# A change to a kernel

A Trainium2 kernel in raw Bass. Each change is traced through the code before it is run; then its result is given, and at the end why.

## The inputs

From the reference program:

~~~python
D_MODEL = 1024
BATCH = 1
SEQ = 256
DEPTH = 2
HEAD_DIM = 64
N_Q_HEADS = 8
N_KV_HEADS = 2
GQA_GROUP = N_Q_HEADS // N_KV_HEADS
ATTN_WIDTH = N_Q_HEADS * HEAD_DIM
KV_WIDTH = N_KV_HEADS * HEAD_DIM
QKV_COLS = ATTN_WIDTH + 2 * KV_WIDTH
CONV_WIDTH = D_MODEL - ATTN_WIDTH
IN_COLS = QKV_COLS + 3 * CONV_WIDTH
D_FF = 2752
BLOCK = 128
WINDOW = 128
N_BUCKETS = 32
MAX_DISTANCE = 128
GRID_W = 64
ROPE_THETA = 10000.0
SHORT_K = 3
HYENA_EMB = 33
HYENA_FILTER_WIDTH = 64
HYENA_MIN_DECAY = math.log(1e-2) / 0.3
HYENA_MAX_DECAY = math.log(1e-2) / 1.5
EPS = 1e-6
NEG_INF = -1e30
N_EVEN = (DEPTH + 1) // 2
N_ODD = DEPTH // 2
DEPTH_2 = 1
MEM_LEN = 256
LRU_WIDTH = 512
LRU_BLOCKS = 8
LRU_BLOCK = LRU_WIDTH // LRU_BLOCKS
CONV_WIDTH_2 = 4
LRU_C = 8.0
MLA_HEADS = 8
QK_NOPE = 64
QK_ROPE = 32
QK_HEAD = QK_NOPE + QK_ROPE
V_DIM = 64
Q_LORA = 256
KV_LORA = 128
MLA_WIDTH = MLA_HEADS * V_DIM
Q_BLOCK = 128
MIX_WIDTH = LRU_WIDTH + MLA_WIDTH
OFF_Y = LRU_WIDTH
MEM_HEADS = 4
def setup_inputs(seed=0):
    out = dict(first_inputs(seed))
    for name, value in second_inputs(seed + 1).items():
        if name != "x":
            out[name + "_2"] = value
    return out
def setup_inputs(seed=0):
    import zlib
    import numpy as np
    out = dict(_drawn_inputs(seed))
    spreads = {}
    factors = {'rel_table': 3.23,
     'norm_g': 3.282,
     'a_qk_g': 8.0,
     'a_sink': 8.0,
     'b_conv_b': 7.248,
     'c_qk_g': 8.0,
     'd_conv_b': 4.168,
     'd_f_b1': 4.389,
     'd_f_b2': 4.673,
     'd_f_b3': 3.906,
     'd_f_freq': 7.364,
     'lru_b_a_2': 64.0,
     'lru_b_i_2': 64.0,
     'q_a_norm_2': 2.679,
     'mla_q_norm_2': 3.827,
     'mla_k_norm_2': 2.885,
     'mem_attn_norm_2': 8.0,
     'mem_norm_2': 8.0,
     'mem_q_norm_2': 8.0,
     'mem_k_norm_2': 8.0,
     'ffn_conv_b_2': 64.0,
     'lru_conv_b_2': 3.65,
     'lru_out_norm_2': 4.334,
     'mla_out_norm_2': 4.944,
     'ffn_norm_2': 8.0}
    for name, (base, spread) in spreads.items():
        noise = np.random.default_rng([zlib.crc32(name.encode()), seed]).standard_normal(out[name].shape)
        drawn = base * np.exp(spread * noise) if base else spread * noise
        out[name] = __import__('jax').numpy.asarray(drawn.astype(out[name].dtype))
    for name, factor in factors.items():
        out[name] = (out[name] * factor).astype(out[name].dtype)
    return out
~~~

## The kernel

This version passes the check below. Parts that the changes do not touch are left out, as marked.

~~~python
import math
import numpy as np
import concourse.bass as bass
from concourse import mybir
ACT = mybir.ActivationFunctionType
ALU = mybir.AluOpType
AXX = mybir.AxisListType.X
F32 = mybir.dt.float32
F32R = mybir.dt.float32r
I32 = mybir.dt.int32
P = 128
S = 256
# ... lines 13 to 15 left out
NFF = 22
UNIT = 8 * P
ITEM = 3 * UNIT
MOD_ROWS = ITEM // D
# ... lines 20 to 33 left out
    at, out = 0, {}
# ... lines 35 to 108 left out
ITEMS, UNITS = stream_plan()
WEIGHTS = [name for name, _ in ITEMS if name[0] not in ("mod", "lru")]
PLACE = {name: i for i, name in enumerate(WEIGHTS)}
COLS = dict(ITEMS)
ITEM_AT = {name: i for i, (name, _) in enumerate(ITEMS)}
UNIT_AT = {name: i for i, (name, _, _) in enumerate(UNITS)}
WIN0_ORDER = list(range(7)) + [k + c for c in range(4) for k in (11, 15, 7)]
WIN1_ORDER = list(range(7)) + [k + c for c in range(4) for k in (11, 15)] + list(range(7, 11))
# ... lines 117 to 124 stand in the diff
    def sem(self, family):
        if family not in self.sems:
            self.sems[family] = self.nc.alloc_semaphore(family)
        return self.sems[family]
    def mark(self, family, *key, n=1):
        self.now[family] = self.now.get(family, 0) + n
        assert (family, key) not in self.found, (family, key)
        self.found[family, key] = self.now[family]
        return self.sem(family), n
    def at(self, family, *key):
        if self.known is not None:
            return self.sem(family), self.known[family, key]
        return self.sem(family), 1
def build(nc, stream, param_d, const_d, bias_d, filter_d, x_d, mem_d, pos_d, c_d, out_d, known):
    sig = Signals(nc, known)
    mark, at = sig.mark, sig.at
    def sb(name, cols, dt=F32):
        return nc.alloc_sbuf_tensor(name, [P, cols], dt)
# ... lines 143 to 148 left out
    X = chunks("X", KD)
# ... lines 150 to 156 left out
    PR = sb("PR", NPROJ * PW)[:, :].rearrange("p (c t) -> p c t", t=PW)
    pr_flat = PR.rearrange("p c t -> p (c t)")
    scr = sb("scr", 2 * ITEM)
    knorm, cond = sb("knorm", 8), sb("cond", D)
    modv = sb("modv", 144)
    adav = sb("adav", 2 * 3 * 16)[:, :].rearrange("p (i k c) -> p i k c", k=2, c=8)
# ... lines 163 to 172 stand in the diff
    mrope = chunks("mrope", 2)
    rel_line_d = nc.dram_tensor("rel_line", [8, 512], F32)
    bank = [nc.alloc_psum_tensor(f"bank{b}", [P, 512], F32)[:, :] for b in range(8)]
    def halves(name):
        return (MH, ML) if name in ("a", "wout0", "c", "wout1", "wmk") else (XH, XL)
    mod_slots = [scr[:, 0:ITEM], scr[:, ITEM:2 * ITEM], pr_flat[:, 0:ITEM], att[:, :], kf_mix[:, 0:ITEM],
                 ring[:, (RING - 1) * ITEM:RING * ITEM]]
    rel = scr[:, ITEM:2 * ITEM].rearrange("p (h m) -> p h m", m=384)
    sc = scr[:, 0:1024].rearrange("p (a q k) -> p a q k", a=2, q=2)
# ... lines 182 to 185 left out
    def prm(name, i=0, n=1, rows=P):
        a = PARAM[name][0] + i
        return par[0:rows, a:a + n]
# ... lines 189 to 198 left out
    ident = cst("ident")
# ... lines 200 to 213 left out
        last = {}
# ... lines 215 to 229 left out
    def raw(u):
        _, item, col = UNITS[u]
        return slot(item)[:, col:col + UNIT]
    def part(which, u, k, m=P):
# ... lines 234 to 282 left out
    q_neg = {a: rates[:, 16:16 + 2 * n].rearrange("p (t h) -> p h t", t=2) for a, n in (("m", 8), ("e", 4))}
    q_eps = rates[:, 32:34]
    kr = tmp[64:96, 0, :]
    HEADS = {
# ... lines 287 to 297 left out
    def gqa_head(h):
        lo = HD * (h % 2)
        return dict(q=PR[lo:lo + HD, h // 2, body], k=PR[lo:lo + HD, 4 + h // 4, body],
                    v=[V[:, t, HD * (h // 4):HD * (h // 4) + HD] for t in range(2)])
    def mla_head(h):
        return dict(q=q96[h], k=k96[h], v=[V[:, t, 64 * h:64 * h + 64] for t in range(2)])
    def mem_head(h):
        return dict(q=PR[:, h, body], k=MK[h], v=[MV[:, t, P * h:P * h + P] for t in range(2)])
    ATT = {
# ... lines 307 to 314 stand in the diff
        banks = ATT[a].get("banks", (0, 1, 2, 3))
        return banks[c % len(banks)]
    def turn_bank(a, h):
        banks = ATT[a].get("turn", (6, 7))
        return banks[h % len(banks)]
    PROJ = {name: dict(n=n, kc=KD, per=1) for name, n in
            (("win0", 19), ("win1", 19), ("win2", 12), ("wout0", 8), ("wout1", 8), ("wout2", 8), ("wmk", 4), ("wmq", 4))}
# ... lines 322 to 353 left out
    ZT = scr[:, 2048:3072].rearrange("p (t c) -> p t c", t=2)
    Y = scr[:, 3072:5120].rearrange("p (a f c) -> p a f c", a=2, f=2)
    YT = scr[:, 5120:5632]
    h_dec = scr[:, 3264:5312].rearrange("p (a t c) -> p a t c", a=2, t=2)
# ... lines 358 to 364 stand in the diff
           dict(X=scr4(16), R=scr4(20), I=kf4(1), A=kf4(0))]
    gel = PR[:, 4:8, body]
# ... lines 367 to 369 left out
    def first_unit(name):
        return UNIT_AT[name, 0]
# ... lines 372 to 382 left out
    with nc.Block() as block:
        @block.sync
        def _(sp):
# ... lines 386 to 388 left out
            for name, n in ITEMS:
# ... lines 390 to 402 left out
                elif name[0] == "lru":
                    sp.wait_ge(*at("mod_read", 2 * MOD_ITEMS - 1))
                    sp.dma_start(att[:, 0:n], stream[ITEM_AT[name], :, 0:n]).then_inc(*mark("lru_landed", n=16))
# ... lines 406 to 430 left out
                if name == ("ffn", 2, 1):
                    sp.wait_ge(*at("mod_read", MODS_OF[2][0] - 1))
                    sp.dma_start(scr[:, 0:N_FILTER], filter_d).then_inc(*mark("filter_in", n=16))
# ... lines 434 to 441 left out
        def _(pe):
            reader = {}
            def take(b, *who):
                if b in reader:
                    pe.wait_ge(*at(*reader[b]))
                reader[b] = who
# ... lines 448 to 459 left out
            def norm_follows(k):
                def between(j):
# ... lines 462 to 464 left out
                return between
# ... lines 466 to 468 left out
            def ffn(f):
                key = ("sub", f // 2, 2 * (f % 2)) if f < 4 else "ffn2"
# ... lines 471 to 477 stand in the diff
                        o = b[:, a * S:(a + 1) * S]
# ... lines 479 to 636 left out
            def rope(k):
                cos, sin, swap, r = ROPES[k]
                for i, j in enumerate(ROPE_ORDER[k]):
                    b = SWAP_BANK[k][i % len(SWAP_BANK[k])]
                    take(b, "turned_sin", k, j)
# ... lines 642 to 644 left out
            def attention(a, waits, fill=lambda h, k: None, lead=lambda: None):
                A = ATT[a]
# ... lines 647 to 657 stand in the diff
                    per = P // A["dv"]
                    c, lo = h // per, A["dv"] * (h % per)
                    if h % per == 0:
                        take(att_bank(a, c), *att_read(a, c))
                    pe.wait_ge(*at("turned", a, h))
                    for u in range(2):
# ... lines 664 to 671 stand in the diff
                    pe.wait_ge(*at("probs", a, h))
# ... lines 673 to 683 stand in the diff
                    fill(h, 2)
                attend(n - 1)
# ... lines 686 to 724 left out
            def win1_and_attention():
# ... lines 726 to 746 left out
                attention("c", lambda h: [("rotated", "c", h // 2), ("rotated", "c", 4 + h // 4)], fill=fill,
                          lead=lambda: unit("win1", passes, 14))
# ... lines 749 to 856 left out
            def win2_and_attention():
# ... lines 858 to 881 left out
                def lead():
                    unit("wmk", memory, 0)
                    unit("wmk", memory, 1)
# ... lines 885 to 897 left out
            proj("wout2", *[lambda k, f=f: (f, "lru", k) if k < 4 else (f, "mla", k - 4) for f in ("norm_high", "norm_low")],
                 between=norm_follows("memx"), groups=((0, 1, 2, 3), (4, 5, 6, 7)))
# ... lines 900 to 914 left out
        def _(act):
            rstd_read, hstd_read = [], []
            sq_read, cursor = [], [0, 0]
            def split_to(last):
                while cursor[0] <= min(last, len(UNITS) - 1):
                    u = cursor[0]
                    act.wait_ge(*landed(UNITS[u][1]))
                    if u >= PARTS:
                        act.wait_ge(*at(*unit_used(u - PARTS)))
                    act.activation(part_all(WH, u), raw(u), ACT.Copy).then_inc(*mark("high", u))
                    cursor[0] += 1
            def load_table(func):
                act.activation(small[:, 24:25], prm("eps"), func).then_inc(*mark("table", cursor[1]))
# ... lines 928 to 962 left out
            def norm(k, waits, ahead=-1):
# ... lines 964 to 966 left out
                split_to(ahead)
# ... lines 968 to 970 left out
            def ffn(f):
                split_to(up_units(f, 0)[1])
# ... lines 973 to 987 stand in the diff
                    split_to(up_units(f, c)[1] + PARTS)
# ... lines 989 to 996 left out
            def start_step(c):
# ... lines 998 to 1002 left out
                if c == 14:
                    act.wait_ge(*at("lam_abs"))
                    act.activation(rates[:, 0:8], rates[:, 32:40], ACT.Exp, scale=-1.0).then_inc(*mark("lam_exp"))
            def filter_step(c):
# ... lines 1007 to 1019 left out
                if c == 16:
                    act.wait_ge(*at("knorm_sum"))
                    act.activation(knorm[:, 4:8], bank[6][:, 0:4], ACT.Sqrt, bias=prm("eps")).then_inc(*mark("knorm_root"))
                if 17 <= c < 21:
                    a, f = (c - 17) // 2, (c - 17) % 2
                    act.wait_ge(*at("spectrum_sum", a, f))
                    act.activation(KF[:, a, f, :], bank[6 + f], ACT.Copy).then_inc(*mark("spectrum", a, f))
            def copies(name, dst, ahead=PARTS - 1, between=lambda j: None):
# ... lines 1028 to 1030 left out
                for j in range(n):
                    if j % 2 == 0:
                        act.wait_ge(*at("product", name, j))
                        act.activation(dst(j), src_of(name, j), ACT.Copy).then_inc(*mark("act_copied", name, j))
                    split_to(min(u0 + j + PARTS, u0 + n - 1 + ahead))
                    between(j)
            def win1_copies():
                u0 = first_unit("win1")
                split_to(u0)
                for j in range(7):
                    act.wait_ge(*at("product", "win1", j))
                    act.activation(proj_dst("win1", j), src_of("win1", j), ACT.Copy).then_inc(*mark("act_copied", "win1", j))
# ... lines 1043 to 1052 left out
            def middle_tap(j):
                i = WIN1_ORDER[j] - 7
                act.wait_ge(*at("product", "win1", j))
                act.activation(short_dst(j), src_of("win1", j), ACT.Identity, bias=prm("dconv_b", i),
                               scale=prm("dconv_w", 12 + i)).then_inc(*mark("middle_tap", j))
            def win1_with_head(h):
# ... lines 1059 to 1066 left out
                if h == 3:
                    for c in range(4):
                        act.activation(VH[:, c, :], X1[:, c, :], ACT.Copy, scale=prm("skip", c)).then_inc(*mark("skipped", c))
# ... lines 1070 to 1083 left out
            def win0_copy(j):
                act.wait_ge(*at("product", "win0", j))
                act.activation(proj_dst("win0", j), src_of("win0", j), ACT.Copy).then_inc(*mark("act_copied", "win0", j))
# ... lines 1087 to 1097 left out
            def splits_and_norm(name, n, k):
# ... lines 1099 to 1102 left out
                def between(j):
# ... lines 1104 to 1111 left out
            def head_squares(k, waits):
                N = HEADS[k]
                for w in waits:
                    act.wait_ge(*at(*w))
                for w in sq_read[-1:]:
                    act.wait_ge(*at(*w))
                sq_read.append(("head_sum", k))
                for j, s in enumerate(N["src"]):
                    last = act.activation(head_sq(k, j), s, ACT.Square)
                last.then_inc(*mark("head_squared", k))
            def head_root(k):
# ... lines 1123 to 1128 left out
                act.activation(hstd[o:o + 16, :], bank[HEADS[k].get("stat", 6)][o:o + 16, 0:S], ACT.Sqrt, bias=par[o:o + 16, a:a + 1],
                               scale=1.0 / HEADS[k]["width"]).then_inc(*mark("head_root", k))
# ... lines 1131 to 1149 stand in the diff
                    if h % per == per - 1:
                        c = h // per
# ... lines 1152 to 1161 stand in the diff
                    act.activation(pt[:, h % 2, :, :], bank[turn_bank(a, h)].rearrange("p (u q) -> p u q", u=2), ACT.Copy)\
                        .then_inc(*mark("turned", a, h))
                    between(h)
                    if h > 0:
                        leave(h - 1)
                leave(n - 1)
# ... lines 1168 to 1186 left out
            act.wait_ge(*at("stat_sum", "mem"))
            act.activation(norm_rstd("mem"), norm_stat("mem"), ACT.Sqrt, bias=prm("eps"), scale=1.0 / D).then_inc(*mark("stat_root", "mem"))
            def gates(d):
                for g in range(2):
                    for c in range(4):
                        act.wait_ge(*at("lru_product", d, g, c))
                        act.activation(LRU[d]["R" if g == 0 else "I"][:, c, :], bank[c][:, 0:S], ACT.Sigmoid,
                                       bias=prm("l_ba" if g == 0 else "l_bi", 4 * d + c)).then_inc(*mark("lru_gate", d, g, c))
            def rated(func, d, c, o, what):
                act.activation(o, LRU[d]["R"][:, c, :], func, scale=rates[:, 40 + 4 * d + c:41 + 4 * d + c]).then_inc(*mark(what, d, c))
            def evict(j):
                act.wait_ge(*at("product", "win2", j))
                src, c = src_of("win2", j), j - 4
                done = mark("act_copied", "win2", j)
                if j < 2:
                    act.activation(lat[:, j, :], src, ACT.Square).then_inc(*mark("cq_squared", j))
                    act.activation(proj_dst("win2", j), src, ACT.Copy, scale=prm("qa_norm", j)).then_inc(*done)
# ... lines 1204 to 1208 left out
                else:
                    act.activation(proj_dst("win2", j), src, ACT.Copy).then_inc(*done)
                if j == 2:
                    squares("ckv", lambda c: [("act_copied", "win2", 2)])
                if j == 3:
                    act.wait_ge(*at("act_copied", "win2", 3))
# ... lines 1215 to 1217 left out
            def keys_and_values():
                for p in range(4):
                    act.wait_ge(*at("k_product", p))
                    act.activation(k_sq[p][0:64], pair(p, 64), ACT.Square).then_inc(*mark("k_squared", p))
                    act.activation(k96_pairs[p], pair(p, 96), ACT.Copy, scale=prm("mk_nope", rows=96)).then_inc(*mark("k_copied", p))
                    rated(ACT.Tanh, 0, p, LRU[0]["A"][:, p, :], "lru_tanh")
                for t in range(2):
                    act.wait_ge(*at("v_product", t))
                    act.activation(V[:, t, :], bank[6 + t], ACT.Copy).then_inc(*mark("v_copied", t))
            u0 = first_unit("win2")
            split_to(u0)
            for j in range(12):
                if j == 4:
                    highs("mem")
                if j == 10:
                    act.wait_ge(*at("norm_low", "mem", KD - 1))
# ... lines 1234 to 1246 left out
                if 6 <= j < 10:
                    p = j - 6
# ... lines 1249 to 1254 stand in the diff
                if h == 0:
                    act.wait_ge(*at("rotated", 3))
# ... lines 1257 to 1259 left out
                if h == 1:
                    for c in range(4):
                        rated(ACT.Tanh, 1, c, LRU[1]["A"][:, c, :], "lru_tanh")
                    decays(1)
                if h in (1, 2):
# ... lines 1265 to 1276 stand in the diff
                if h == 7:
                    load_table(ACT.Sqrt)
# ... lines 1279 to 1284 left out
            def memory_key(j):
                act.wait_ge(*at("product", "wmk", j))
                act.activation(MK[j], src_of("wmk", j), ACT.Copy).then_inc(*mark("act_copied", "wmk", j))
# ... lines 1288 to 1298 left out
            for t in range(2):
                act.wait_ge(*at("mv_used", 3))
                act.activation(MV[:, t, :], bank[t], ACT.Copy).then_inc(*mark("mv_copied", t))
# ... lines 1302 to 1304 left out
            for j in range(4):
                act.wait_ge(*at("product", "wmq", j))
                act.activation(SQ[:, j, :], src_of("wmq", j), ACT.Square).then_inc(*mark("e_squared", j))
                act.activation(proj_dst("wmq", j), src_of("wmq", j), ACT.Copy, scale=prm("memq_norm")).then_inc(*mark("act_copied", "wmq", j))
# ... lines 1309 to 1311 left out
            act.activation(rates[:, 0:8], bank[6][:, 0:8], ACT.Sqrt, bias=prm("eps"), scale=1.0 / P).then_inc(*mark("e_root"))
# ... lines 1313 to 1317 left out
        def _(pool):
# ... lines 1319 to 1323 left out
            for u, (name, _, _) in enumerate(UNITS):
# ... lines 1325 to 1328 left out
                if name == ("win2", 11):
                    for d in range(2):
                        L = LRU[d]
                        pool.wait_ge(*at("lru_mult", d))
                        pool.tensor_tensor(L["X"], L["A"], L["I"], ALU.mult).then_inc(*mark("lru_add", d))
                    pool.wait_ge(*at("gelu"))
# ... lines 1335 to 1337 left out
                        step(pool.tensor_tensor(h, h, LRU[1]["I"][:, c, :], ALU.add))
# ... lines 1339 to 1345 left out
        def _(dve):
            steps, cursor = [0], [0]
            def link(ins):
                steps[0] += 1
                ins.then_inc(*mark("dve_step", steps[0]))
                dve.wait_ge(*at("dve_step", steps[0]))
            def split_to(last):
                while cursor[0] <= min(last, len(UNITS) - 1):
                    u = cursor[0]
                    if low_engine(u) == "dve":
                        dve.wait_ge(*at("high", u))
                        dve.tensor_tensor(part_all(WL, u), raw(u), part_all(WH, u).bitcast(F32), ALU.subtract)\
                            .then_inc(*mark("low_dve", u))
                    cursor[0] += 1
# ... lines 1360 to 1368 left out
            def norm_root(k):
                dve.wait_ge(*at("stat_root", k))
                link(dve.reciprocal(norm_rstd(k), norm_rstd(k)))
# ... lines 1372 to 1385 left out
                    dve.scalar_tensor_tensor(o, N["src"][:, c, :], N["gain"][:, c:c + 1], norm_rstd(k),
                                             ALU.mult, ALU.mult).then_inc(*mark(*scaled(k, c)))
# ... lines 1388 to 1398 left out
            def mod_row(i, r):
                w = mod_slots[MOD_SLOT[i]][:, r * D:(r + 1) * D]
                col = MOD_ROWS * i + r
                if r == 0:
                    dve.wait_ge(*landed(("mod", i)))
                ins = dve.tensor_tensor_reduce(w, w, cond[:, :], 1.0, prm("b_mod", col), ALU.mult, ALU.add,
                                               accum_out=modv[:, col:col + 1])
# ... lines 1406 to 1429 left out
            def conv(o, src, first, taps, w, b, last=None):
                tap = lambda k: src[:, first + k:first + k + S]
                link(dve.tensor_scalar(o, tap(0), w(0), b, ALU.mult, ALU.add))
                for k in range(1, taps):
                    ins = dve.scalar_tensor_tensor(o, tap(k), w(k), o, ALU.mult, ALU.add)
                    if k < taps - 1 or last is None:
                        link(ins)
                    else:
# ... lines 1438 to 1455 stand in the diff
                    else:
                        second = bank[4 + c % 2][:, S:2 * S]
                    dve.wait_ge(*at("silu", f, c))
                    if c >= 1:
                        dve.wait_ge(*at("gated", f, c - 1))
                    dve.tensor_tensor(G32, SG[:, c % 2, :], second, ALU.mult).then_inc(*mark("g32", f, c))
                    dve.wait_ge(*at("g32", f, c))
# ... lines 1463 to 1489 left out
            def start_step(c):
                if c == 9:
                    dve.wait_ge(*at("line_sum"))
                    dve.wait_ge(*at("bias_in"))
                    dve.tensor_tensor(line, bank[6][0:8, :], bst("mask", 8), ALU.add).then_inc(*mark("line_ready"))
# ... lines 1495 to 1570 left out
            def head_inverse(k):
                o = HEADS[k]["base"]
                dve.wait_ge(*at("head_root", k))
                dve.reciprocal(hstd[o:o + 16, :], hstd[o:o + 16, :]).then_inc(*mark("head_rstd", k))
# ... lines 1575 to 1580 left out
            def rope(k, first=0, n=8):
                cos, sin, _, r = ROPES[k]
                order = ROPE_ORDER[k]
                for i, j in list(enumerate(order))[first:first + n]:
# ... lines 1585 to 1587 left out
                    if i >= 2:
                        dve.wait_ge(*at("rotated", k, order[i - 2]))
# ... lines 1590 to 1621 stand in the diff
                    dve.wait_ge(*at("mixed", a, c))
# ... lines 1623 to 1645 stand in the diff
                low(n // per - 1)
            dve.wait_ge(*at("par_in"))
# ... lines 1648 to 1653 left out
            for l in range(2):
# ... lines 1655 to 1661 left out
                if l == 0:
# ... lines 1663 to 1673 left out
                    def conv_unit(j):
                        c, role = conv_role(j)
                        src, g, o = src_of(name, j), PR[:, 11 + c, :], MIX[:, 4 + c, :]
                        if role == "factor":
                            dve.wait_ge(*at("act_copied", name, j - 1))
# ... lines 1679 to 1691 left out
                    def with_head(h):
# ... lines 1693 to 1696 left out
                else:
                    u0 = first_unit(name)
                    def short_conv(j):
# ... lines 1700 to 1702 left out
                        dve.scalar_tensor_tensor(o[:, 0:S - 1], src[:, 1:S], prm("dconv_w", 24 + i), o[:, 0:S - 1],
                                                 ALU.mult, ALU.add).then_inc(*mark("short_conv", j))
# ... lines 1705 to 1728 left out
                    def spectra_mult(h):
# ... lines 1730 to 1739 left out
                        dve.tensor_tensor(Y[:, 1, h, :], Y[:, 1, h, :], YT, ALU.add).then_inc(*mark("spectra_mult", h))
                    def gated(c):
                        dve.wait_ge(*at("skipped", c))
                        dve.wait_ge(*at("conv_sum", c))
                        dve.scalar_tensor_tensor(X1[:, c, :], bank[CONV_BANK[c]][:, 0:S], knorm[:, c:c + 1],
                                                 VH[:, c, :], ALU.mult, ALU.add).then_inc(*mark("convolved", c))
# ... lines 1746 to 1749 left out
                    def with_head(h):
# ... lines 1751 to 1761 left out
                    attention("c", with_head)
                    gated(2)
                    gated(3)
                dve.wait_ge(*at("ada_gate", l, 1))
                resid(f"wout{l}", adav[:, 3 * l + 1, 1, :])
# ... lines 1767 to 1773 stand in the diff
                a = PARAM["mk_norm"][0], PARAM["mk_swap"][0]
                g, gs = (par[64:96, i:i + 1] for i in a)
                dve.scalar_tensor_tensor(t, bank[7][64:96, S:2 * S], gs, sin, ALU.mult, ALU.mult)
                link(dve.scalar_tensor_tensor(kr, bank[7][64:96, 0:S], g, cos, ALU.mult, ALU.mult))
                dve.tensor_tensor(kr, kr, t, ALU.add).then_inc(*mark("kr_turned"))
            def lru_convs(c):
                dve.wait_ge(*at("act_copied", "win2", 4 + c))
# ... lines 1781 to 1790 left out
            def q_rope(p):
                dve.wait_ge(*at("q_squared", p))
                gs = par[64:96, PARAM["mq_swap"][0]:PARAM["mq_swap"][0] + 1]
                for i in range(2):
                    cols = slice(i * S, (i + 1) * S)
                    dve.scalar_tensor_tensor(SG[64:96, i, :], bank[6 + p % 2][64:96, cols], gs, mrope[64:96, 1, :], ALU.mult, ALU.mult)
                    ins = dve.scalar_tensor_tensor(q96[2 * p + i], bank[4 + p % 2][0:96, cols], prm("mq_norm", rows=96), mrope[0:96, 0, :],
                                                   ALU.mult, ALU.mult)
                ins.then_inc(*mark("q_turned", p))
                dve.wait_ge(*at("q_turned", p))
                for i in range(2):
                    q = MIX[64:96, 2 * p + i, :]
                    ins = dve.tensor_tensor(q, q, SG[64:96, i, :], ALU.add)
                ins.then_inc(*mark("rotated", p))
                dve.wait_ge(*at("rotated", p))
            u0 = first_unit("win2")
            split_to(u0)
# ... lines 1808 to 1832 stand in the diff
            for p in range(4):
                dve.wait_ge(*at("head_spread", "mk", 2 * p + 1))
                dve.tensor_tensor(k96_pairs[p], k96_pairs[p], bank[4 + p][0:96, :].rearrange("p (h t) -> p h t", h=2), ALU.mult)\
                    .then_inc(*mark("head_normed", "mk", p))
            def gated_input(d):
                L = LRU[d]
                dve.wait_ge(*at("lru_gate", d, 1, 3))
                link(dve.tensor_tensor(L["I"], L["I"], L["X"], ALU.mult))
            def variance(d):
# ... lines 1842 to 1844 left out
                dve.scalar_tensor_tensor(L["A"], L["X"], 1.0, L["A"], ALU.add, ALU.mult).then_inc(*mark("lru_var", d))
            def states(d):
                L = LRU[d]
                dve.wait_ge(*at("lru_add", d))
                for c in range(4):
                    a_, b_, h_ = L["R"][:, c, :], L["X"][:, c, :], L["I"][:, c, :]
# ... lines 1851 to 1871 stand in the diff
            norm_scale("mla", range(4))
            norm_lows("lru")
            norm_lows("mla")
            resid("wout2", None, lambda m: head_inverse("memk") if m == 2 else None)
            norm("memx", lambda: split_to(first_unit("wmq") + 1))
            head_scale("memk")
# ... lines 1878 to 1958 left out
    for n, src in (("a", "a_qk_g"), ("c", "c_qk_g")):
        for k, what in enumerate(("qg", "kg")):
            put_p(f"{n}_{what}", np.tile(f[src][0, k], 2)[:, None])
    put_p("sink", np.tile(f["a_sink"][0], (P, 1)))
    for name, src in (("bconv_w", "b_conv_w"), ("bconv_b", "b_conv_b"), ("dconv_w", "d_conv_w"), ("dconv_b", "d_conv_b"),
                      ("skip", "d_skip"), ("attn_norm", "attn_norm_2"), ("lconv_w", "lru_conv_w_2"),
                      ("lconv_b", "lru_conv_b_2"), ("l_ba", "lru_b_a_2"), ("l_bi", "lru_b_i_2"), ("l_lam", "lru_lambda_2"),
                      ("qa_norm", "q_a_norm_2"), ("kva_norm", "kv_a_norm_2"), ("lru_norm", "lru_out_norm_2"),
                      ("mla_norm", "mla_out_norm_2"), ("mem_attn_norm", "mem_attn_norm_2"), ("mem_norm", "mem_norm_2"),
                      ("memq_norm", "mem_q_norm_2"), ("memk_norm", "mem_k_norm_2"), ("ffn_norm", "ffn_norm_2"),
# ... lines 1969 to 1975 left out
    for name, src in (("mq_swap", "mla_q_norm_2"), ("mk_swap", "mla_k_norm_2")):
# ... lines 1977 to 2016 left out
        for g, src in enumerate(("lru_w_a_2", "lru_w_i_2")):
# ... lines 2018 to 2052 left out
~~~

## The check

Each version is built for the chip and then run in the instruction-level simulator with its race detector on. The run must end, and the outputs must be finite and agree with the reference within bounds. A version can fail by a data race, a semaphore race, a deadlock, NaN or inf, wrong values, a read of memory that it has not written, or a refusal by the build. The simulator fills memory that was never written with NaN and refuses most reads of bytes that still belong to an earlier tile.

## Change 1, to the kernel above

~~~diff
--- before.py
+++ after.py
@@ -117,8 +117,7 @@
 def conv_role(j):
     return (j - 7) // 3, ("input", "factor", "gate")[(j - 7) % 3]
 def low_engine(u):
-    name = UNITS[u][0]
-    return "pool" if name[0] == "w2" and name[1] == 4 else "dve"
+    return "dve"
 class Signals:
     def __init__(self, nc, known):
         self.nc, self.known, self.now, self.sems, self.found = nc, known, {}, {}, {}
@@ -163,10 +162,10 @@
     SG, GH, GL = chunks("SG", 2), chunks("GH", 2, F32R), chunks("GL", 2, F32R)
     hstd = sb("hstd", S)
     att = sb("att", ITEM)
-    pr = att[:, 0:1024].rearrange("p (a q k) -> p a q k", a=2, q=2)
+    pr = [att[:, a:a + 512].rearrange("p (q k) -> p q k", q=2) for a in (0, 512, 2048, 2560)]
     pt = att[:, 1024:2048].rearrange("p (a k q) -> p a k q", a=2, k=2)
     V = att[:, 2048:3072].rearrange("p (t n) -> p t n", t=2)
-    small = sb("small", 25)
+    small = sb("small", 57)
     rates = sb("rates", 48)
     tmp = chunks("tmp", 2)
     G32 = tmp[:, 1, :]
@@ -307,8 +306,16 @@
         "a": dict(heads=[gqa_head(h) for h in range(8)], dv=64, scale=HD ** -0.5, sink=True, banks=(2, 3)),
         "c": dict(heads=[gqa_head(h) for h in range(8)], dv=64, scale=HD ** -0.5, sink=False, banks=(3,), turn=(6,)),
         "m": dict(heads=[mla_head(h) for h in range(8)], dv=64, scale=None, sink=False, banks=(2, 3)),
-        "e": dict(heads=[mem_head(h) for h in range(4)], dv=P, scale=None, sink=False),
+        "e": dict(heads=[mem_head(h) for h in range(4)], dv=P, scale=None, sink=False, banks=(0, 1), score_banks=(4, 5, 2, 3)),
     }
+    def score_bank(a, h):
+        banks = ATT[a].get("score_banks", (4, 5))
+        return banks[h % len(banks)]
+    def slot_of(a, h):
+        return h % len(ATT[a].get("score_banks", (4, 5)))
+    def stat_cols(what, i):
+        a = 25 + 8 * ("neg", "den", "rden", "max").index(what) if what != "sink" else 8
+        return small[:, a + 2 * i:a + 2 * i + 2]
     def att_out(a, c):
         return bank[att_bank(a, c)][:, 0:S]
     def att_bank(a, c):
@@ -358,7 +365,6 @@
     eo = MIX.rearrange("p c t -> p (c t)").rearrange("p (a t c) -> p a t c", a=2, t=2)
     sq_f = SQ.rearrange("p c t -> p (c t)").rearrange("p (a t c) -> p a t c", a=2, t=2)
     net = scr[:, 2496:2496 + 3 * S].rearrange("p (a t) -> p a t", t=S)
-    gu = scr[:, 0:2 * 2 * (S + 2)].rearrange("p (r a t) -> p r a t", r=2, a=2)
     guc = scr[:, 2048:2048 + 4 * S].rearrange("p (r a t) -> p r a t", r=2, a=2)
     kf4 = lambda i: kf_flat[:, 1024 * i:1024 * (i + 1)].rearrange("p (c t) -> p c t", t=S)
     LRU = [dict(X=scr4(0), R=scr4(4), I=scr4(8), A=scr4(12)),
@@ -471,7 +477,7 @@
                 follows = (("sub", 0, 1), ("sub", 1, 0), ("sub", 1, 1), "attn2", None)[f]
                 def up(c):
                     b = bank[4 + c % 2]
-                    take(4 + c % 2, *(("g32", f, c) if f < 4 else ("up_padded", c)))
+                    take(4 + c % 2, *(("g32", f, c) if f < 4 else ("up_conv", c)))
                     if c == 0:
                         return first_up(b)
                     for a, u in enumerate(up_units(f, c)):
@@ -647,11 +653,12 @@
                 n = len(A["heads"])
                 def scores(h):
                     hd = A["heads"][h]
-                    take(4 + h % 2, *(("scored", a, h) if A["sink"] else ("exped", a, h)))
+                    b = score_bank(a, h)
+                    take(b, *(("scored", a, h) if A["sink"] else ("exped", a, h)))
                     for w in waits(h):
                         pe.wait_ge(*at(*w))
                     for t in range(2):
-                        last = pe.matmul(bank[4 + h % 2][:, t * S:(t + 1) * S], hd["q"][:, t * P:(t + 1) * P],
+                        last = pe.matmul(bank[b][:, t * S:(t + 1) * S], hd["q"][:, t * P:(t + 1) * P],
                                          hd["k"], start=True, stop=True)
                     last.then_inc(*mark("scores", a, h))
                 def attend(h):
@@ -664,8 +671,9 @@
                         last = pe.matmul(att_out(a, c)[lo:lo + A["dv"], :], A["heads"][h]["v"][u], pt[:, h % 2, u, :],
                                          start=(u == 0), stop=(u == 1))
                     last.then_inc(*mark("attended", a, h))
-                scores(0)
-                scores(1)
+                ahead = len(A.get("score_banks", (4, 5)))
+                for h in range(ahead):
+                    scores(h)
                 lead()
                 for h in range(n):
                     take(turn_bank(a, h), "turned", a, h)
@@ -673,11 +681,11 @@
                     for t in range(2):
                         for u in range(2):
                             last = pe.transpose(bank[turn_bank(a, h)][:, u * S + t * P:u * S + (t + 1) * P],
-                                                pr[:, h % 2, t, u * P:(u + 1) * P], ident)
+                                                pr[slot_of(a, h)][:, t, u * P:(u + 1) * P], ident)
                     last.then_inc(*mark("probs_turned", a, h))
                     fill(h, 0)
-                    if h + 2 < n:
-                        scores(h + 2)
+                    if h + ahead < n:
+                        scores(h + ahead)
                     fill(h, 1)
                     if h > 0:
                         attend(h - 1)
@@ -973,15 +981,16 @@
                 for c in range(NFF):
                     act.wait_ge(*at("ffn_up", f, c))
                     if f == 4:
-                        if c == 0:
-                            act.wait_ge(*at("gu_pads"))
                         if c >= 2:
-                            act.wait_ge(*at("up_conv", c - 2))
-                        act.activation(gu[:, c % 2, :, 1:1 + S], bank[4 + c % 2].rearrange("p (a t) -> p a t", a=2), ACT.Copy)\
-                            .then_inc(*mark("up_padded", c))
+                            act.wait_ge(*at("g32", 4, c - 2))
+                        for a in range(2):
+                            col = a * NFF + c
+                            last = act.activation(guc[:, c % 2, a, :], bank[4 + c % 2][:, a * S:(a + 1) * S], ACT.Identity,
+                                                  bias=prm("fconv_b", col), scale=prm("fconv_w", 2 * NFF + col))
+                        last.then_inc(*mark("up_tap", c))
                         split_to(up_units(f, c)[0] + PARTS)
                         act.wait_ge(*at("up_conv_g", c))
-                    if c >= 2:
+                    if c >= 2 and f < 4:
                         act.wait_ge(*at("g32", f, c - 2))
                     act.activation(SG[:, c % 2, :], guc[:, c % 2, 0, :] if f == 4 else bank[4 + c % 2][:, 0:S], ACT.Silu)\
                         .then_inc(*mark("silu", f, c))
@@ -1131,19 +1140,19 @@
             def attention(a, between=lambda h: None):
                 A = ATT[a]
                 n = len(A["heads"])
+                ahead = len(A.get("score_banks", (4, 5)))
                 def exps(h):
+                    i = slot_of(a, h)
+                    neg, den = stat_cols("neg", i), stat_cols("den", i)
                     act.wait_ge(*at("negmax", a, h))
-                    if h >= 2:
-                        act.wait_ge(*at("probs_turned", a, h - 2))
+                    if h >= ahead:
+                        act.wait_ge(*at("probs_turned", a, h - ahead))
                     if A["sink"]:
-                        act.activation(small[:, 8 + 2 * (h % 2):10 + 2 * (h % 2)], small[:, 2 * (h % 2):2 * (h % 2) + 2],
-                                       ACT.Exp, bias=prm("sink", h)).then_inc(*mark("sink_exped", a, h))
+                        act.activation(stat_cols("sink", i), neg, ACT.Exp, bias=prm("sink", h)).then_inc(*mark("sink_exped", a, h))
                     for t in range(2):
-                        src = sc[:, h % 2, t, :] if A["sink"] else bank[4 + h % 2][:, t * S:(t + 1) * S]
+                        src = sc[:, h % 2, t, :] if A["sink"] else bank[score_bank(a, h)][:, t * S:(t + 1) * S]
                         scale = 1.0 if A["sink"] else q_rate[a][:, h, t:t + 1] if a in q_rate else A["scale"]
-                        last = act.activation(pr[:, h % 2, t, :], src, ACT.Exp, bias=small[:, 2 * (h % 2) + t:2 * (h % 2) + t + 1],
-                                              scale=scale,
-                                              accum_out=small[:, 4 + 2 * (h % 2) + t:5 + 2 * (h % 2) + t])
+                        last = act.activation(pr[i][:, t, :], src, ACT.Exp, bias=neg[:, t:t + 1], scale=scale, accum_out=den[:, t:t + 1])
                     last.then_inc(*mark("exped", a, h))
                 def leave(h):
                     per = P // A["dv"]
@@ -1152,10 +1161,11 @@
                         act.wait_ge(*at("attended", a, h))
                         o = PR[:, c, body] if a == "m" else halves(a)[0][:, c, :]
                         act.activation(o, att_out(a, c), ACT.Copy).then_inc(*mark("mixed", a, c))
-                exps(0)
+                for h in range(ahead - 1):
+                    exps(h)
                 for h in range(n):
-                    if h + 1 < n:
-                        exps(h + 1)
+                    if h + ahead - 1 < n:
+                        exps(h + ahead - 1)
                     act.wait_ge(*at("probs_turned", a, h))
                     if h >= 2:
                         act.wait_ge(*at("attended", a, h - 2))
@@ -1249,6 +1259,7 @@
                     act.wait_ge(*at("q_product", p))
                     act.activation(SQ[0:96, 2 * p:2 * p + 2, :], pair(p, 96), ACT.Square).then_inc(*mark("q_squared", p))
             split_to(first_unit("wmk"))
+            act.activation(gel, gel, ACT.Gelu_apprx_tanh).then_inc(*mark("gelu"))
             load_table(ACT.Exp)
             split_to(first_unit("wmk") + 3)
             def with_head(h):
@@ -1265,12 +1276,12 @@
                     memory_key(1 + h)
                 if h < 5:
                     split_to(first_unit("wmv") + (0, 1, 2, 3, 3)[h])
+                if h == 5:
+                    head_squares("memk", [("act_copied", "wmk", 3)])
                 if h == 3:
-                    head_squares("memk", [("act_copied", "wmk", 3)])
                     for d in range(2):
                         act.wait_ge(*at("lru_var", d))
                         act.activation(LRU[d]["A"], LRU[d]["A"], ACT.Sqrt, scale=-1.0).then_inc(*mark("lru_mult", d))
-                    act.activation(gel, gel, ACT.Gelu_apprx_tanh).then_inc(*mark("gelu"))
                     load_table(ACT.Exp)
                 if h in (5, 6):
                     split_to(first_unit("wout2") + h - 4)
@@ -1438,18 +1449,20 @@
                         ins.then_inc(*mark(*last))
             def ffn(f):
                 split_to(up_units(f, 0)[1])
-                if f == 4:
-                    link(dve.memset(gu[:, :, :, :], 0.0))
-                    dve.memset(small[:, 0:1], 0.0).then_inc(*mark("gu_pads"))
                 for c in range(NFF):
                     if f == 4:
-                        dve.wait_ge(*at("up_padded", c))
-                        if c >= 2:
-                            dve.wait_ge(*at("silu", 4, c - 2))
-                        for a in range(2):
-                            col = a * NFF + c
-                            conv(guc[:, c % 2, a, :], gu[:, c % 2, a, :], 0, 3, lambda k: prm("fconv_w", 2 * NFF * k + col),
-                                 prm("fconv_b", col), last=("up_conv_g" if a == 0 else "up_conv", c))
+                        dve.wait_ge(*at("up_tap", c))
+                        b = bank[4 + c % 2]
+                        for k in (0, 2):
+                            for a in range(2):
+                                col = a * NFF + c
+                                o, src = guc[:, c % 2, a, :], b[:, a * S:(a + 1) * S]
+                                o, src = (o[:, 1:S], src[:, 0:S - 1]) if k == 0 else (o[:, 0:S - 1], src[:, 1:S])
+                                ins = dve.scalar_tensor_tensor(o, src, prm("fconv_w", 2 * NFF * k + col), o, ALU.mult, ALU.add)
+                                if k == 2:
+                                    ins.then_inc(*mark("up_conv_g" if a == 0 else "up_conv", c))
+                            if k == 0:
+                                link(ins)
                         split_to(up_units(f, c)[0] + PARTS)
                         dve.wait_ge(*at("up_conv", c))
                         second = guc[:, c % 2, 1, :]
@@ -1590,32 +1603,42 @@
                     dve.tensor_tensor(t, bank[SWAP_BANK[k][i % len(SWAP_BANK[k])]][0:r, 0:S], sin, ALU.mult).then_inc(*mark("turned_sin", k, j))
                     link(dve.tensor_tensor(s, s, cos, ALU.mult))
                     dve.tensor_tensor(s, s, t, ALU.add).then_inc(*mark("rotated", k, j))
-            def attention(a, between=lambda h: None, after=lambda h: None):
+            def attention(a, between=lambda h: None, after=lambda h: None, lead=lambda: None):
                 A = ATT[a]
                 n = len(A["heads"])
                 per = P // A["dv"]
-                def neg(h):
-                    return small[:, 2 * (h % 2):2 * (h % 2) + 2]
+                ahead = len(A.get("score_banks", (4, 5)))
                 def maxima(h):
+                    i = slot_of(a, h)
+                    mx, neg, b = stat_cols("max", i), stat_cols("neg", i), bank[score_bank(a, h)]
                     dve.wait_ge(*at("scores", a, h))
-                    if h >= 2:
-                        dve.wait_ge(*at("exped", a, h - 2))
-                    mx = small[:, 12 + 2 * (h % 2):14 + 2 * (h % 2)]
+                    if h >= ahead:
+                        dve.wait_ge(*at("exped", a, h - ahead))
                     if A["sink"]:
                         for t in range(2):
-                            ins = dve.scalar_tensor_tensor(sc[:, h % 2, t, :], bank[4 + h % 2][:, t * S:(t + 1) * S], A["scale"],
+                            ins = dve.scalar_tensor_tensor(sc[:, h % 2, t, :], b[:, t * S:(t + 1) * S], A["scale"],
                                                            rel[:, h, P * t:P * t + S][:, ::-1], ALU.mult, ALU.add)
                         ins.then_inc(*mark("scored", a, h))
                         dve.wait_ge(*at("scored", a, h))
                         link(dve.tensor_reduce(mx, sc[:, h % 2], AXX, ALU.max))
-                        ins = dve.tensor_scalar(neg(h), mx, prm("sink", h), -1.0, ALU.max, ALU.mult)
+                        ins = dve.tensor_scalar(neg, mx, prm("sink", h), -1.0, ALU.max, ALU.mult)
                     else:
-                        link(dve.tensor_reduce(mx, bank[4 + h % 2].rearrange("p (q k) -> p q k", q=2), AXX, ALU.max))
+                        link(dve.tensor_reduce(mx, b.rearrange("p (q k) -> p q k", q=2), AXX, ALU.max))
                         if a in q_neg:
-                            ins = dve.tensor_tensor(neg(h), mx, q_neg[a][:, h, :], ALU.mult)
+                            ins = dve.tensor_tensor(neg, mx, q_neg[a][:, h, :], ALU.mult)
                         else:
-                            ins = dve.tensor_scalar(neg(h), mx, -A["scale"], None, ALU.mult)
+                            ins = dve.tensor_scalar(neg, mx, -A["scale"], None, ALU.mult)
                     ins.then_inc(*mark("negmax", a, h))
+                def probs(h):
+                    i = slot_of(a, h)
+                    den, rden = stat_cols("den", i), stat_cols("rden", i)
+                    dve.wait_ge(*at("exped", a, h))
+                    if A["sink"]:
+                        link(dve.tensor_tensor(den, den, stat_cols("sink", i), ALU.add))
+                    link(dve.reciprocal(rden, den))
+                    for t in range(2):
+                        last = dve.tensor_scalar(pr[i][:, t, :], pr[i][:, t, :], rden[:, t:t + 1], None, ALU.mult)
+                    last.then_inc(*mark("probs", a, h))
                 def low(c):
                     if a == "m":
                         return
@@ -1623,23 +1646,18 @@
                     mh, ml = halves(a)
                     dve.tensor_tensor(ml[:, c, :], att_out(a, c), mh[:, c, :].bitcast(F32), ALU.subtract)\
                         .then_inc(*mark("low_att", a, c))
-                maxima(0)
-                maxima(1)
+                for h in range(ahead):
+                    maxima(h)
+                lead()
+                probs(0)
                 for h in range(n):
-                    dve.wait_ge(*at("exped", a, h))
-                    den = small[:, 4 + 2 * (h % 2):6 + 2 * (h % 2)]
-                    if A["sink"]:
-                        link(dve.tensor_tensor(den, den, small[:, 8 + 2 * (h % 2):10 + 2 * (h % 2)], ALU.add))
-                    rden = small[:, 16 + 2 * (h % 2):18 + 2 * (h % 2)]
-                    link(dve.reciprocal(rden, den))
-                    for t in range(2):
-                        last = dve.tensor_scalar(pr[:, h % 2, t, :], pr[:, h % 2, t, :], rden[:, t:t + 1], None, ALU.mult)
-                    last.then_inc(*mark("probs", a, h))
                     if h > 1 and (h - 1) % per == 0:
                         low((h - 1) // per - 1)
                     between(h)
-                    if h + 2 < n:
-                        maxima(h + 2)
+                    if h + ahead < n:
+                        maxima(h + ahead)
+                    if h + 1 < n:
+                        probs(h + 1)
                     after(h)
                 if per == 1:
                     low(n - 2)
@@ -1767,7 +1785,6 @@
                 norm(("sub", l, 2), lambda: split_to(up_units(2 * l + 1, 0)[1]))
                 ffn(2 * l + 1)
             norm("attn2", lambda: split_to(first_unit("win2") + 1))
-            norm_root("mem")
             def key_rope():
                 dve.wait_ge(*at("kr_product"))
                 cos, sin, t = mrope[64:96, 0, :], mrope[64:96, 1, :], SG[64:96, 0, :]
@@ -1808,25 +1825,27 @@
             dve.wait_ge(*at("mrope", 1))
             for j in range(12):
                 split_to(min(u0 + j + PARTS, u0 + 11))
+                if j == 0:
+                    norm_root("mem")
                 if j in (1, 2):
                     norm_scale("mem", range(4 * j - 4, 4 * j))
                 if j == 4:
                     key_rope()
                 if j == 5:
                     norm("ckv")
+                if 7 <= j < 11:
+                    q_rope(j - 7)
                 if 5 <= j < 9:
                     lru_convs(j - 5)
-                if j == 6:
+                if j == 9:
                     norm_lows("mem")
-                if 7 <= j < 11:
-                    q_rope(j - 7)
+            head_inverse("mk")
             dve.wait_ge(*at("q_stat"))
             sums = bank[6]
             link(dve.tensor_scalar(q_eps, sums[:, 16:18], 96 * EPS / 256, 96 * EPS * EPS, ALU.mult, ALU.add))
             for t in range(2):
                 ins = dve.tensor_scalar(rates[:, 8 * t:8 * t + 8], sums[:, 8 * t:8 * t + 8], q_eps[:, t:t + 1], None, ALU.add)
             ins.then_inc(*mark("q_var"))
-            head_inverse("mk")
             dve.wait_ge(*at("q_root"))
             link(dve.reciprocal(rates[:, 0:16], rates[:, 0:16]))
             link(dve.tensor_scalar(rates[:, 16:32], rates[:, 0:16], -1.0, None, ALU.mult))
@@ -1851,21 +1870,20 @@
                     if d == 1:
                         a_, b_, h_ = a_[:, ::-1], b_[:, ::-1], h_[:, ::-1]
                     dve.tensor_tensor_scan(h_, a_, b_, 0.0, ALU.mult, ALU.add).then_inc(*mark("lru_state", d, c))
-            split_to(first_unit("wmk") + 1)
             def with_head(h):
                 if h == 0:
                     split_to(first_unit("wmk") + 3)
-                    gated_input(0)
-                    gated_input(1)
+                if h < 5:
+                    split_to(first_unit("wmv") + (0, 1, 2, 3, 3)[h])
+                if h < 2:
+                    gated_input(h)
                 if 1 <= h < 3:
                     variance(h - 1)
-                if h < 5:
-                    split_to(first_unit("wmv") + (0, 1, 2, 3, 3)[h])
                 if h in (4, 5):
                     states(h - 4)
                 if h in (5, 6):
                     split_to(first_unit("wout2") + h - 4)
-            attention("m", after=with_head)
+            attention("m", after=with_head, lead=lambda: split_to(first_unit("wmk") + 1))
             norm_root("lru")
             norm_scale("lru", range(4))
             norm_root("mla")
~~~

### Trace

1. The hunks in order.
- `low_engine` always returns "dve", so the pool no longer splits w2 units of ffn 4.
- `pr` becomes four 512-column slots of `att`, at 0, 512, 2048 and 2560. `small` grows from 25 to 57 columns.
- "e" gets att banks 0, 1 and score banks 4, 5, 2, 3; helpers `score_bank`, `slot_of` and `stat_cols` appear.
- `gu` goes. PE `take` for f=4 names `up_conv`.
- PE attention issues `ahead` scores first.
- ACT ffn 4 writes the middle tap straight to `guc`. ACT attention runs `ahead - 1` exps early.
- Gelu moves before `load_table(ACT.Exp)`; head squares of memk move from h=3 to h=5.
- DVE ffn 4 does the outer taps from PSUM. DVE attention gains `probs` and `lead`.
- DVE moves `norm_root("mem")`, `q_rope`, `norm_lows("mem")`, `head_inverse("mk")` and the lru steps.

2. Space and columns. `stat_cols` gives neg 25..32, den 33..40, rden 41..48 and max 49..56, with i up to 3. The last slice is 55:57, inside 57. Sink uses 8 + 2i with i < 2, so 8..11, and `load_table` writes column 24. Nothing overlaps. Growth is 128 bytes less nothing else.

3. Do pr slots 2 and 3 destroy V? V is `att[:, 2048:3072]`, exactly those slots. Only "e" has four score banks, so "a", "c" and "m" use slots 0 and 1. V's last reader is `attended("m", 7)`, and ACT waits for it in `leave(7)` before any "e" exp. "e" itself reads `MV`. The `attended` wait closes the hazard.

4. Attention "e", n=4, ahead=4. PE: scores 0..3 go to banks 4, 5, 2, 3, each after `take`. DVE: maxima 0..3 have no `exped` wait, then probs(0). ACT: exps 0, 1, 2, then at h=0 exps(3). PE h=0 transposes slot 0 into bank 6 and h=1 slot 1 into bank 7. attend(0) runs in iteration 1 into bank 0, attend(1) in iteration 2 into bank 1, and attend(2) in iteration 3 takes bank 0 again. Its release needs low(0), which DVE issues at h=2 after `mixed` 0, which ACT produces in iteration 1. attend(3) needs low(1), issued at DVE h=3, after `mixed` 1 from ACT iteration 2. No cycle. Scores, turns and outputs use disjoint banks 2–5, 6–7 and 0–1. The body of `att_read` is left out.

5. Two-slot attention. DVE order is maxima 0, maxima 1, probs 0, then per h: low, between, maxima(h+2), probs(h+1), after. The old order was probs(h), low, between, maxima(h+2), after. Only `after` moves, behind probs(h+1). At h=0, probs(1) needs `exped` 1, which ACT issues at the top of iteration 0. In the middle, h=3: maxima(5) needs scores 5, following transpose 3, and probs(4) needs `exped` 4 from ACT iteration 3, after between(2). between(2) includes memory_key(3), needing wmk units already split at DVE after(0). At h=7 there is no further probs. It drains.

6. Reuse of statistics. neg slot: `maxima(h)` waits for `exped(h - ahead)`. den slot: `exps(h)` waits for `probs_turned(h - ahead)`, which follows `probs`. The sink statistic is read through a link in that same probs, so one wait covers both. max and rden are written and linked on DVE.

7. `lead` on DVE for "m". PE issues scores 0 and 1 before its own lead uses wmk 0 and 1. DVE maxima 0 and 1 wait only for scores, then split. ACT may stall in `split_to(first_unit("wmk") + 3)` on used units, yet the maxima need nothing from ACT's exps. That ordering is safe.

8. LRU steps. gated_input(0) after h=0, gated_input(1) and variance(0) after h=1, variance(1) after h=2. ACT at between(3) waits for `lru_var` 0 and 1. DVE's after(2) sits behind probs(3), which needs exped(3) from ACT iteration 2, before between(3). Pool's `lru_add` follows `lru_mult`, hence both gated inputs by DVE order. states(0) at h=4 follows between(3). Closed.

9. ffn 4. The old conv used padded taps. Now ACT writes w1·x + b, with index `2 * NFF + col` matching k=1. DVE adds x[0:S-1] to o[1:S] for k=0 and x[1:S] to o[0:S-1] for k=2, equal to zero padding. The link follows the a=1, k=0 instruction; the a=0 one is earlier in the strict FIFO. For c=0, ACT waits `ffn_up` and DVE waits `up_tap`. For c=2, ACT waits `g32` 0, whose DVE instruction read guc half 1 after `silu` 0 read half 0. For c=21, slot 1 and bank 5 behave alike. PE releases the bank at `up_conv`, after ACT's `up_tap` and the last DVE read. ACT and DVE access the same bank only in sequence. One PSUM input per DVE instruction, fp32 SBUF output: legal.

10. Removed waits. `gu_pads` and `up_padded` lose producer and printed consumers together. The pool's low marks go with `low_engine`; the lookup that uses it is left out.

11. Gelu. `act.activation(gel, gel, ...)` rewrites PR chunks 4..7 right after the win2 loop. Is chunk 7 ordered after its own copy at j=11? No printed `act_copied` wait stands directly before it, whereas j=2 and j=3 do wait on such marks. Lines 1234 to 1246 are left out, and they must hold the gates and the key and value calls. `gates` reads banks 0..3, whose matmuls would need earlier readers released; that could order it. The printed lines neither prove nor refute this. It is the leading risk. Readers of `gel` wait on `gelu`, which now comes earlier.

12. win2 reordering. norm_root("mem") at j=0 precedes norm_scale at j=1. q_rope(0) at j=7 waits `q_squared` 0 from ACT j=6; q_rope(1) at j=8 waits ACT j=7, then lru_convs(3) waits `act_copied` 7. A stall would need ACT to run the gates before its j=7 squares, in unseen lines. norm_lows at j=9 precedes ACT's wait at j=10, and its predecessor q_rope(2) needs only ACT j=8. `head_inverse("mk")` before `q_stat` stalls only if ACT's `q_root` precedes its mk root; that order is also left out.

13. memk squares at h=5 are followed by `head_inverse` in wout2 at m=2. The PE sum sits in unseen lines; a consumer before transpose 5 would stall, but none is printed.

14. Weighing. Every printed path closes, and the residual doubts lie in left-out lines. The riskiest new access whose lines are printed is the exp write into pr slot 2 over V, closed by `act.wait_ge(*at("attended", a, h))` in `leave`. The least supported is the early Gelu on chunk 7, a possible data race. The forecast is a pass.

Verdict before the run: it passes the check (chance of passing: 68 in 100).

### Result

The version failed with a data race.

~~~text
RaceCondition: Single-core race (core 0)
READ(PR) without proper synchronization with prior op WRITE(PR) which is Activation instruction #749, but this READ is only synchronized with Activation instructions through #747.
Prior Instruction I-14803 : ACT Activation wait:S[product]>=66 out=[dt.float32@PR_set+1837:[[4978, 128], [1, 256]]] in=[dt.float32@bank3_set:[[512, 128], [1, 256]], 0, 1, 0] func=ActivationFunctionType.Copy  update:S[act_copied]++1
Current Instruction I-14807 : ACT Activation out=[dt.float32@PR_set+1051:[[4978, 128], [262, 4], [1, 256]]] in=[dt.float32@PR_set+1051:[[4978, 128], [262, 4], [1, 256]], 0, 1, 0] func=ActivationFunctionType.Gelu_apprx_tanh  update:S[gelu]++1
~~~

## Trying a fix

Step 11 found this fault. The left-out lines supply no wait: instruction #749, the copy for j=11, writes PR at 1837 = 1051 + 3·262, the fourth chunk of `gel`. The moved Gelu reads it synchronized only through #747. It needs `act_copied` 11 immediately before it.

~~~diff
--- before.py
+++ after.py
@@ -1260,4 +1260,5 @@
                     act.activation(SQ[0:96, 2 * p:2 * p + 2, :], pair(p, 96), ACT.Square).then_inc(*mark("q_squared", p))
             split_to(first_unit("wmk"))
+            act.wait_ge(*at("act_copied", "win2", 11))
             act.activation(gel, gel, ACT.Gelu_apprx_tanh).then_inc(*mark("gelu"))
             load_table(ACT.Exp)
~~~

The copy for j=11 is issued earlier on the same engine and already increments `act_copied`, so the wait cannot deadlock. Its cumulative count also covers the earlier win2 copies of the chunks that `gel` reads. No space or signal count changes. The remaining risk is a second fault hidden behind this one, such as the later memk squares or the reordered Vector work, whose partners are partly left out. A pass is more likely than not. Chance of passing: 77 in 100.

The patched version passed the check.

The pass confirms that a wait on `act_copied` 11 clears the reported race; the patched version was not run on a chip. It cures the fault and keeps the early Gelu, giving up only its freedom to start before that copy completes. That #749 is the copy for j=11 was inferred: the destination mapping is left out. No run tested the other hunks alone.

## Why change 1 failed

The deciding rule comes from the message: on ScalarE a same-engine read after write needs a wait or an explicit drain that covers the writer, and queue order does not count. Engine pipelines are deep, so a data dependency within one engine often needs a wait too.

Before the change the Gelu stood at h == 3, after waits on `probs_turned` and `lru_var`; a chain through other engines likely covered the copy.

The Trainium skill's VectorE page measures stale same-engine reads, one for a ScalarE accumulator output. The chunk in question is read last here, so harm on a chip is unclear and not run.

The trace in hindsight. Step 11 reached the right place, then let a possible chain through `gates` and bank reuse count in favour of the version. No printed wait established that chain. Step 14 named the early Gelu as the least supported access and a possible data race, yet still forecast a pass. Its sentence that every printed path closes was false: by step 11 no printed wait closed the read of chunk 7.

The printed code gave stronger evidence. `evict` issues the copy with `.then_inc(*done)`. Readers of such copies wait even on the same engine: `squares("ckv", lambda c: [("act_copied", "win2", 2)])` and `act.wait_ge(*at("act_copied", "win2", 3))`. Such waits would be pointless if ACT queue order sufficed. The moved Gelu had lost its old place behind `act.wait_ge(*at("lru_var", d))` and received no replacement. A wait that only covers an earlier product or gate cannot cover a copy issued after it. That should have put data race ahead of a pass.

To carry over. When an instruction is moved earlier on its engine, find for everything it reads a wait or an explicit drain that covers the last write, directly or through other engines, same-engine writes included. If on ScalarE only queue order or an assumed chain remains, forecast a race under this checker.
